# A change to a kernel

A Trainium2 kernel in raw Bass. Each change is traced through the code before it is run; then its result is given, and at the end why.

## The inputs

From the reference program:

~~~python
D_MODEL = 1024
BATCH = 1
SEQ = 512
DEPTH = 2
ATT_HEADS = 8
ATT_KV_HEADS = 2
HEAD_DIM = 64
IDX_HEADS = 8
IDX_DIM = 64
TOPK_MAX = 256
Q_BLOCK = 128
ROPE_THETA = 10000.0
RWKV_HEADS = 4
RWKV_HEAD = 64
RWKV_DECAY_LORA = 32
RWKV_A_LORA = 32
RWKV_MV_LORA = 32
RWKV_GATE_LORA = 64
RWKV_GN_EPS = 64e-5
GDN_HEADS = 4
GDN_HEAD = 64
GDN_CONV = 4
GDN_CHUNK = 64
D_FF = 2816
NORM_EPS = 1e-6
ATT_W = ATT_HEADS * HEAD_DIM
KV_W = ATT_KV_HEADS * HEAD_DIM
RWKV_W = RWKV_HEADS * RWKV_HEAD
GDN_W = GDN_HEADS * GDN_HEAD
MIX_W = ATT_W + RWKV_W + GDN_W
ATT_SPLITS = (ATT_W, KV_W, KV_W, IDX_HEADS * IDX_DIM, IDX_DIM, IDX_HEADS)
RWKV_SPLITS = (RWKV_W, RWKV_W, RWKV_W, RWKV_DECAY_LORA, RWKV_A_LORA, RWKV_GATE_LORA)
GDN_SPLITS = (GDN_W, GDN_W, GDN_W, GDN_W, GDN_HEADS, GDN_HEADS)
RWKV_IN = sum(RWKV_SPLITS)
GROUP_SPLITS = (sum(ATT_SPLITS), RWKV_IN, sum(GDN_SPLITS))
IN_W = sum(GROUP_SPLITS)
GRID_W = 64
CTX_LEN = 256
N_EVEN = (DEPTH + 1) // 2
N_ODD = DEPTH // 2
def setup_inputs(seed=0):
    out = dict(first_inputs(seed))
    for name, value in second_inputs(seed + 1).items():
        if name != "x":
            out[name + "_2"] = value
    return out
def setup_inputs(seed=0):
    import zlib
    import numpy as np
    out = dict(_drawn_inputs(seed))
    spreads = {}
    factors = {'att_q_norm': 8.0,
     'att_k_norm': 8.0,
     'rwkv_a0': 3.08,
     'rwkv_gn_w': 5.625,
     'rwkv_gn_b': 5.206,
     'rwkv_v0': 8.0,
     'rwkv_v_down': 7.233,
     'rwkv_v_up': 7.099,
     'gdn_o_norm': 4.679,
     'ctx_2': 6.401,
     'ada_b_2': 2.751,
     'norm1_g_2': 2.783,
     'norm2_g_2': 4.311,
     'q_norm_g_2': 8.0,
     'kv_norm_g_2': 8.0,
     'q_gain_2': 8.0,
     'k_gain_2': 8.0}
    for name, (base, spread) in spreads.items():
        noise = np.random.default_rng([zlib.crc32(name.encode()), seed]).standard_normal(out[name].shape)
        drawn = base * np.exp(spread * noise) if base else spread * noise
        out[name] = __import__('jax').numpy.asarray(drawn.astype(out[name].dtype))
    for name, factor in factors.items():
        out[name] = (out[name] * factor).astype(out[name].dtype)
    return out
~~~

## The kernel

This version passes the check below. Parts that the changes do not touch are left out, as marked.

~~~python
from contextlib import ExitStack
import numpy as np
import concourse.bass as bass
from concourse import mybir
P = 128
T = 512
D = 1024
KD = D // P
FF = 2816
NF = FF // P
DEPTH = 2
TB = T // P
CTX = 256
TK = T + CTX
HD = 64
QKD = 96
NORM_EPS = 1e-6
RING = 4
FFN_ORDER = (7, 4, 5, 6, 0, 1, 2, 3)
# ... lines 20 to 28 left out
PHASES = []
# ... lines 30 to 34 left out
BASE = {}
N_TILES = 0
for _name, _n in PHASES:
    BASE[_name] = N_TILES
    N_TILES += _n
assert N_TILES % RING == 0
ADA_TILES = DEPTH * 6 * KD
ADA_PER_FFN = ADA_TILES // 4
# ... lines 43 to 57 left out
CONSTS = [("ident", P), ("ones", P), ("ones_head", P), ("rot", P), ("cos", T), ("sin", T), ("strict", P), ("incl", P),
          ("causal_neg", P), ("decay_neg", P), ("sel_pair", 2 * P), ("sel_head", 4 * P), ("eps", 4), ("levels", N_LEVELS * P)]
CONSTS_2 = [("rot2", P), ("cos2", T), ("sin2", T)]
CONST_AT = {}
# ... lines 62 to 70 left out
EPS_NORM, EPS_L2, EPS_GN, EPS_ONE = range(4)
GN_EPS = 64e-5
# ... lines 73 to 76 left out
ROW_WI, ROW_B, ROW_A = 0, 32, 64
DECAY = float(np.exp(-0.5))
def build_program(nc, io, out):
    run = [n for n, _ in PHASES]
    last_tile = max(BASE[n] + dict(PHASES)[n] for n in run)
    stream_tiles = -(-last_tile // RING) * RING
    with ExitStack() as ctx:
        def sb(name, shape, dt=F32):
            return ctx.enter_context(nc.sbuf_tensor(name, shape, dt))
        S = {}
        def sem(*names):
            for name in names:
                S[name] = ctx.enter_context(nc.semaphore(name))
        x = sb("x", [P, KD, T])
        consts = sb("consts", [P, N_CONSTS - SMALL_LEVEL * P])
        masks = sb("masks", [P, 62])
        params = sb("params", [P, N_PARAMS])
# ... lines 94 to 100 stand in the diff
        gmod = sb("gmod", [P, 2, KD])
        stat = sb("stat", [P, 200])
        lora = sb("lora", [P, DEPTH, 2 * P])
# ... lines 104 to 114 left out
        with ExitStack() as ffn_scope:
            a_hi = ffn_scope.enter_context(nc.sbuf_tensor("a_hi", [P, NF, T], F32R))
            a_lo = ffn_scope.enter_context(nc.sbuf_tensor("a_lo", [P, NF, T], F32R))
            ada_raw = ffn_scope.enter_context(nc.sbuf_tensor("ada_raw", [P, 2, TILE], F32))
        with ExitStack() as mla_scope:
            def rounded(name, shape):
                return mla_scope.enter_context(nc.sbuf_tensor(name, shape, F32R))
# ... lines 122 to 128 left out
        mem = sb("mem", [P, 48, T])
        ps = ctx.enter_context(nc.psum_tensor("ps", [P, 8, T], F32))
        def const(name, lo=0, n=P):
            return consts[:, CONST_AT[name] + lo:CONST_AT[name] + lo + n]
        def param(name, c=0, n=1):
            return params[:, PARAM_AT[name] + c:PARAM_AT[name] + c + n]
        def cond_rows(n):
            rows = [sq[:, :, :].rearrange("p s t -> p (s t)")]
            if n == 0:
                rows.append(mem[:, 2 * NF - 2:2 * NF, :].rearrange("p s t -> p (s t)"))
            return rows
        def eps(which):
            return const("eps", which, 1)
# ... lines 142 to 147 left out
        def att_unit(m):
            return {1: U_MISC, 11: U_V}.get(m, m)
# ... lines 150 to 172 left out
        HALF = T // 2
# ... lines 174 to 196 left out
        RAW_NEXT = {"ffn0": "att_in0", "mix_out0": "ffn1", "ffn1": "ffn2", "ffn2": "att_in1", "mix_out1": "ffn3"}
        RAW = {after: name for name, after in RAW_NEXT.items()}
        def raw_parts(name):
            if RAW[name].startswith("ffn"):
                return h_hi, h_lo
            return a_lo[:, 6:6 + KD, :], a_lo[:, 6 + KD:6 + 2 * KD, :]
        def raw_order(name):
            return FFN_ORDER if RAW[name].startswith("ffn") else tuple(range(KD))
        def raw_gain(name, k):
            n = int(name[-1])
            return param("ffn_g" if name.startswith("ffn") else "mix_g", KD * n + k)
        def raw_rstd(name):
            return mem[:, 27 if name.startswith("ffn") else 47, :]
# ... lines 210 to 245 left out
            return ada[:, which, q:q + KD]
        x_loaded = [ctx.enter_context(nc.semaphore(f"x_loaded{s}")) for s in range(2)]
        w_loaded = [ctx.enter_context(nc.semaphore(f"w_loaded{s}")) for s in range(RING)]
# ... lines 249 to 255 stand in the diff
        sem("proj_out", "rot_ready", "roped", "head_sq", "head_sum", "head_std", "head_inv", "head_spread", "head_done")
        sem("wi_ready", "v_ready", "v_out", "index_ready", "relu_ready", "score_added", "bonus_taken")
        sem("s_ready", "max_ready", "p_ready", "p_turned", "pt_out", "pv_done", "o_taken", "ot_ready", "y_att_out")
        sem("shifted", "lora_in", "lora_ready", "gates_ready", "decay_in", "decay_ready", "kk_in", "vf_moved", "vd_ready", "vd_out",
            "vu_ready", "v_gate", "bonus_in", "bonus_sum", "rwkv_ready", "turned", "turned_out")
        sem("conv_ready", "conv_act", "sp_in", "sp_exp", "sp_ln", "g_ready", "beta_ready", "g_turned", "g_taken", "spread_ready", "spread_taken", "eg_ready", "dt_ready",
            "kd_ready", "gdn_ready")
        sem("gram_ready", "gram_taken", "small_ready", "diagonal_ready", "diagonal_spread", "t1_ready", "t1_out", "dx_ready", "merged16", "merged32", "merged64", "a_gram_ready", "a_gram_out",
            "r_ready", "r_out", "u_ready", "u_out", "y_ready", "y_out", "s_next", "s_out")
        sem("mean_ready", "centred")
        sem("ctx_loaded", "consts2_loaded", "ctx_sq", "ctx_sum", "ctx_std", "ctx_f", "ctx_hi", "ctx_ready", "ctx_out",
# ... lines 267 to 269 left out
        block = ctx.enter_context(nc.Block())
        @block.sync
        def _(sp):
            first, last = 2 * P, CONST_AT["eps"]
            half = KD // 2
            x_t = io["x_t"].rearrange("(k p) t -> p k t", p=P)
            sp.dma_start(x[:, 0:half, :], x_t[:, 0:half, :]).then_inc(x_loaded[0], 16)
            sp.dma_start(consts[:, 0:first], io["consts"][:, 0:first]).then_inc(S["basics_loaded"], 16)
            levels, merge = CONST_AT["levels"], CONST_AT["levels"] + SMALL_LEVEL * P
            sp.dma_start(consts[:, last:levels], io["consts"][:, last:levels]).then_inc(S["basics_loaded"], 16)
# ... lines 280 to 304 left out
        def _(act):
            seen = {}
            def due(name, n=1):
                seen[name] = seen.get(name, 0) + n
                return seen[name]
            def link(ins):
                ins.then_inc(S["act_order"], 1)
                act.wait_ge(S["act_order"], due("act_order"))
            def round_tile(t, i=None, step=RING):
                if i is None and t >= stream_tiles:
                    return
                turn = t // RING + 1
                act.wait_ge(w_loaded[t % RING], 16 * turn if i is None else 16 * i + 16 * turn)
                nc.scalar.activation(w_hi[:, t % RING, :], w_raw[:, t % RING, :], ACT.Copy).then_inc(S["w_hi_ready"], 1)
            def square_x(n, k, updates):
                if updates:
# ... lines 321 to 344 stand in the diff
                        act.wait_ge(S["raw_used"], due("raw_used"))
# ... lines 346 to 353 stand in the diff
                    if not updates and 3 <= n < 5:
# ... lines 355 to 366 stand in the diff
                        square_x(k - 1, k - 1, updates + 1)
                        if after:
                            raise_raw(after, k - 1)
                seen["raw_early"] = KD - 2
                seen["early"] = KD - 2
                seen["late_tiles"] = [base + KD - 1 + 4]
            def round_h(chunks, shift=None):
                for n, k in enumerate(chunks):
                    act.wait_ge(S["hf_ready"], due("hf_ready"))
                    if shift is None:
                        ins = nc.scalar.activation(h_hi[:, k, :], sil[:, n % 2, :], ACT.Copy)
                    else:
                        ins = nc.scalar.activation(h_hi[:, k, :], sil[:, n % 2, :], ACT.Identity, bias=shift(k))
# ... lines 380 to 385 stand in the diff
                if raw:
# ... lines 387 to 400 stand in the diff
                        act.wait_ge(S["a_ready"], NF * n + 2 * i + (j + 1))
# ... lines 402 to 407 stand in the diff
                            round_tile(base + 4 + 2 * j, i)
                            round_tile(base + 5 + 2 * j, i)
                        if n < 4:
                            act.wait_ge(S["ada_used"], ADA_PER_FFN * n + 2 * i + (j + 1))
                            act.dma_start(ada_raw[:, 1 - j, :], io["ada_tiles"][2 * i + (ADA_PER_FFN * n + j + 1)]).then_inc(ada_loaded[1 - j], 16)
                        act.wait_ge(S["af_ready"], NF * n + 2 * i + (j + 3))
                        nc.scalar.activation(a_hi[:, 2 * i + j, :], sil[:, j, :], ACT.Copy).then_inc(S["a_hi_ready"], 1)
# ... lines 415 to 418 left out
                if n < 4:
                    act.wait_ge(S["ada_used"], ADA_PER_FFN * n + NF + 1)
# ... lines 421 to 424 left out
                with act.Fori(0, 2) as i:
                    for r in range(RING):
                        round_tile(down + 6 + r, i)
                for t in range(down + 10, down + 13):
                    round_tile(t + 4)
# ... lines 430 to 435 stand in the diff
                        for c in range(KD // 2):
                            raise_raw(after, FFN_ORDER[c])
                    seen["early"] = seen["raw_early"] = KD // 2
# ... lines 439 to 443 left out
            def head_roots(bank, chunks, scale, which_eps):
                act.wait_ge(S["head_sum"], due("head_sum"))
                n = 2 * TB * chunks
                nc.scalar.activation(head_tok[:, 0:n], ps[:, bank, 0:n], ACT.Sqrt, scale=scale, bias=eps(which_eps)).then_inc(S["head_std"], 1)
            def attention(l, order, updates):
                base = BASE[f"att_in{l}"]
                norm_raw(f"att_in{l}", updates)
                def index_relus(p):
                    n = INDEX_PAIRS[p][0]
                    w = (n + 1) * P
                    for x in range(2):
                        i = due("relu") - 1
                        act.wait_ge(S["index_ready"], i + 1)
                        if i >= 2:
                            act.wait_ge(S["score_added"], i - 1)
                        nc.scalar.activation(mem[:, 43 + x, 0:w], ps[:, 5 + x, 0:w], ACT.Relu).then_inc(S["relu_ready"], 1)
                for m in range(ATT_TILES):
                    act.wait_ge(S["w_used"], base + m + 1)
                    nc.scalar.activation(mem[:, att_unit(m), :], ps[:, 4 + m if m < 2 else m % 2, :], ACT.Copy).then_inc(S["proj_out"], 1)
                    if m >= 2:
                        round_tile(base + m + 4)
                    done = due("proj_out")
                    if U_K <= m < U_K + 5:
                        act.wait_ge(S["proj_out"], done)
                        nc.scalar.activation(mem[:, 33 + m - U_K, :], mem[:, m, :], ACT.Square).then_inc(S["head_sq"], 1)
# ... lines 469 to 471 left out
                for m in range(REC_TILES):
# ... lines 473 to 478 left out
                    nc.scalar.activation(rec_out(m), ps[:, m % 2, :], ACT.Copy).then_inc(S["proj_out"], 1)
                    if m == 0:
                        act.wait_ge(S["v_ready"], l + 1)
                        nc.scalar.activation(mem[:, 45, :], ps[:, 7, :], ACT.Copy).then_inc(S["v_out"], 1)
# ... lines 483 to 760 left out
            updates, order = 0, range(KD)
            for name in run:
                l = int(name[-1]) if name[-1].isdigit() else None
                if name.startswith("ffn"):
                    ffn(l, order, updates, (lambda k: ada_col(l - 4, 3, k)) if l >= 4 else None)
                    updates, order = updates + 1, FFN_ORDER
# ... lines 767 to 770 left out
                if name.startswith("mix_out"):
                    recurrences(l, updates)
                    updates, order = updates + 1, range(KD)
                if name == "mla_out":
                    mla(order, updates)
                    updates, order = updates + 1, range(KD)
                if name == "fourier_out":
                    fourier(order, updates)
                    updates, order = updates + 1, range(KD)
        @block.vector
        def _(dve):
            seen = {}
            def due(name, n=1):
                seen[name] = seen.get(name, 0) + n
                return seen[name]
            def link(ins):
                ins.then_inc(S["dve_order"], 1)
                dve.wait_ge(S["dve_order"], due("dve_order"))
            def split_h(chunks, make, shift=None):
                todo, before = None, seen.get("h_hi_ready", 0)
                for n, k in enumerate(list(chunks) + [None]):
                    if k is not None:
                        if n >= 2:
                            dve.wait_ge(S["h_ready"], before + n - 1)
                        make(k, sil[:, n % 2, :]).then_inc(S["hf_ready"], 1)
                    if todo is not None:
                        dve.wait_ge(S["h_hi_ready"], due("h_hi_ready"))
                        slot, hi = sil[:, (n - 1) % 2, :], h_hi[:, todo, :].bitcast(F32)
                        if shift is None:
                            ins = nc.vector.tensor_tensor(h_lo[:, todo, :], slot, hi, ALU.subtract)
                        else:
# ... lines 802 to 826 stand in the diff
                raw = ada_raw[:, r, :]
                at = 2 * i + (ADA_PER_FFN * n + r)
                column = slice(at, at + 1) if isinstance(i, int) else bass.ds(at, 1)
# ... lines 830 to 832 left out
                nc.vector.scalar_tensor_tensor(raw, raw, 1.0, cond_rows(n)[0], ALU.mult, ALU.mult, accum_out=ada[:, 0, column]).then_inc(S["ada_used"], 1)
            def ffn(n, gain, shift, gate):
                name = f"ffn{n}"
                base, raw, after = BASE[name], name in RAW, RAW_NEXT.get(name)
                norm_x(gain, shift, name if raw else None)
                both = ADA_CTX // 2 if n == 0 else 0
                if n < 4:
                    seen["cond_ready"] = seen.get("cond_ready", 0) + len(cond_rows(n))
                def activations(i, conditions):
                    for j in range(2):
                        if raw and isinstance(i, int) and j == 0:
                            dve.wait_ge(S["h_ready"], seen["h_hi_ready"])
                            dve.wait_ge(S["w_used"], base + 2)
                            nc.vector.tensor_tensor(sil[:, 0, :], ps[:, 0, :], raw_rstd(name), ALU.mult).then_inc(S["raw_scaled"], 1)
                            dve.wait_ge(S["silu_ready"], NF * n + 1)
                            link(nc.vector.tensor_tensor(sil[:, 0, :], sil[:, 0, :], ps[:, 1, :], ALU.mult))
                            nc.vector.tensor_tensor(sil[:, 0, :], sil[:, 0, :], raw_rstd(name), ALU.mult).then_inc(S["af_ready"], 1)
                        else:
                            dve.wait_ge(S["silu_ready"], NF * n + 2 * i + (j + 1))
                            nc.vector.tensor_tensor(sil[:, j, :], sil[:, j, :], ps[:, 2 * j + 1, :], ALU.mult).then_inc(S["af_ready"], 1)
                        dve.wait_ge(S["a_hi_ready"], NF * n + 2 * i + (j + 1))
                        nc.vector.tensor_tensor(a_lo[:, 2 * i + j, :], sil[:, j, :], a_hi[:, 2 * i + j, :].bitcast(F32),
# ... lines 855 to 864 left out
                if n < 4:
                    for j in range(ADA_PER_FFN - NF):
                        ada_tile(n, j, NF // 2, 1)
                    lo = ADA_PER_FFN * n
                    dve.wait_ge(S["ada_used"], lo + ADA_PER_FFN + 1)
# ... lines 870 to 873 left out
                for half in (1, 0):
                    for d, k in enumerate(FFN_ORDER[4 - 4 * half:8 - 4 * half]):
                        if d < 3:
                            dve.wait_ge(S["down_added"], 3 * (NF * n + (NF // 2) * (2 - half) - 1) + d + 1)
# ... lines 878 to 883 stand in the diff
                seen["raw_early"] = KD // 2
            nc.vector.memset(stat[:, 0:100], 0.0).then_inc(S["af_ready"], 2)
# ... lines 886 to 888 left out
            for loaded in x_loaded:
                dve.wait_ge(loaded, 16)
            def rope(unit, cos, sin, rows=slice(0, P), temp=38):
# ... lines 892 to 896 left out
                nc.vector.tensor_tensor(mem[rows, unit, :], mem[rows, unit, :], t, ALU.add).then_inc(S["roped"], 1)
# ... lines 898 to 903 left out
            def attention(l):
# ... lines 905 to 909 left out
                first = seen.get("proj_out", 0)
                dve.wait_ge(S["proj_out"], first + 2)
                rstd = raw_rstd(f"att_in{l}")
# ... lines 913 to 949 left out
                for s in range(7):
                    if s < 5:
                        gain = param(f"att_k{l}" if s == 0 else f"att_q{l}")
# ... lines 953 to 988 left out
                                ins = V.tensor_tensor_scan(mem[:, 4 + c, blk(n)], const("ones"), mem[:, c, blk(n)], 0.0, ALU.mult, ALU.add)
# ... lines 990 to 1099 left out
                    ins = V.tensor_tensor_scan(g[:, blk(n)], const("ones")[ROW_A:ROW_A + 4, :], s[:, blk(n)], 0.0, ALU.mult, ALU.add)
# ... lines 1101 to 1159 left out
            def substitute(steps):
                V = nc.vector
                for t in steps:
                    w = 16 - t
                    row, product = (buf.rearrange("p h c -> p (h c)")[:, 0:8 * w].rearrange("p (h c) -> p h c", h=8) for buf in (C_ROW, C_PROD))
# ... lines 1165 to 1178 left out
            def core_step(l, n):
# ... lines 1180 to 1182 left out
                half = slice(0, HALF), slice(HALF, T)
# ... lines 1184 to 1230 left out
            def post(l):
# ... lines 1232 to 1235 left out
                V.scalar_tensor_tensor(y, ps[:, 0:2, :], -1.0 / HD, y, ALU.mult, ALU.add).then_inc(S["centred"], 1)
# ... lines 1237 to 1249 left out
                def make(k, slot):
                    if k < 6:
                        return V.tensor_tensor(slot, y[:, k - 4, :], mem[:, 43 + k - 4, :], ALU.mult)
                    return V.tensor_tensor(slot, o[:, k - 6, :], mem[:, U_Z + k - 6, :], ALU.mult)
                split_h(range(4, KD), make)
                base = BASE[f"mix_out{l}"]
# ... lines 1256 to 1261 stand in the diff
            def modulate(layer, part, gain, which=0, slot=0):
                link(nc.vector.scalar_tensor_tensor(gmod[:, slot, :], ada_cols(layer, part + 1, which), 1.0, gain, ALU.add, ALU.mult))
            def add_gated(base, layer):
# ... lines 1265 to 1270 stand in the diff
                modulate(0, 0, param("mix_g", 2 * KD, KD), 1, 1)
                norm_x(lambda k: gmod[:, 0, k:k + 1], lambda k: ada_col(0, 0, k))
                dve.wait_ge(S["ctx_std"], 1)
# ... lines 1274 to 1284 left out
                dve.wait_ge(S["proj_out"], due("proj_out", 6))
# ... lines 1286 to 1393 left out
        def _(pe):
            seen = {}
            def due(name, n=1):
                seen[name] = seen.get(name, 0) + n
                return seen[name]
# ... lines 1399 to 1408 left out
            def first_tiles(t, banks=(0, 1), order=range(KD)):
                pe.wait_ge(S["w_lo_ready"], t + 2)
                for n, k in enumerate(order):
                    pe.wait_ge(S["h_hi_ready"], due("h_ready"))
                    for r in range(2):
                        block, slot = slice(k * P, (k + 1) * P), (t + r) % RING
# ... lines 1415 to 1417 left out
                    for r in range(2):
                        block, slot = slice(k * P, (k + 1) * P), (t + r) % RING
# ... lines 1420 to 1436 stand in the diff
                for j in range(TB):
# ... lines 1438 to 1470 stand in the diff
                    linear_tile(ps[:, 2 * j + 1, :], base + 2 * j + 1, i)
                pe.wait_ge(S["af_ready"], NF * n + 1)
                if raw:
                    raw_tiles(name, (0, 1))
                    pe.wait_ge(S["af_ready"], NF * n + 2)
                    first_tiles(base + 2, (2, 3), raw_order(name))
                else:
                    first_tiles(base)
                    up_pair(0, 1)
# ... lines 1480 to 1495 left out
                for half in (1, 0):
                    if half == 0:
# ... lines 1498 to 1506 stand in the diff
            pe.wait_ge(S["basics_loaded"], 48)
            def head_sums(chunks, bank, column=0):
                for c, chunk in enumerate(chunks):
# ... lines 1510 to 1526 left out
            def attention(l):
                base = BASE[f"att_in{l}"]
                first = seen.get("proj_out", 0)
                rot0 = seen.get("rot", 0)
                def rot(unit):
# ... lines 1532 to 1534 left out
                    nc.tensor.matmul(ps[:, 2 + r % 2, :], const("rot"), mem[:, unit, :], start=True, stop=True).then_inc(S["rot_ready"], 1)
# ... lines 1536 to 1539 left out
                def index_scores(p):
# ... lines 1541 to 1544 left out
                    if done:
                        pe.wait_ge(S["relu_ready"], done)
                    for x in range(2):
                        rows = slice(HD * x, HD * x + HD)
                        nc.tensor.matmul(ps[:, 5 + x, 0:(n + 1) * P], mem[rows, U_QI + c, blk(n)], mem[rows, U_KI, 0:(n + 1) * P],
                                         start=True, stop=True).then_inc(S["index_ready"], 1)
                raw_tiles(f"att_in{l}", (4, 5))
                first_tiles(base + 2, (0, 1), raw_order(f"att_in{l}"))
                for m in range(4, ATT_TILES):
                    pe.wait_ge(S["proj_out"], first + m - 1)
                    linear_tile(ps[:, m % 2, :], base + m)
                    if m == 4:
                        pe.wait_ge(S["raw_evened"], l + 1)
# ... lines 1558 to 1569 left out
                first = seen["proj_out"]
                head0 = seen.get("head_done", 0)
                for m in range(REC_TILES):
                    pe.wait_ge(S["proj_out"], first + m - 1)
                    linear_tile(ps[:, m % 2, :], base + m)
                    if m == 0:
                        pe.wait_ge(S["proj_out"], first)
# ... lines 1577 to 1750 left out
            def core_step(l, n):
# ... lines 1752 to 1758 left out
                last = n - 1
                tm = lambda u, hh: mem[:, u, last * P + HD * hh:last * P + HD * hh + HD]
                both = lambda u: mem[:, u, blk(last)]
                slot = lambda ru, hh, j: ru[:, P * j + HD * hh:P * j + HD * hh + HD]
# ... lines 1763 to 1866 left out
            def post(l):
# ... lines 1868 to 1874 left out
                base = BASE[f"mix_out{l}"]
                out_tiles(base)
            def out_tiles(base, order=range(KD)):
# ... lines 1878 to 1892 stand in the diff
                    ins = nc.tensor.matmul(ps[:, 6, 0:CTX], const("ones"), ctx_sq[:, k, :], start=(k == 0), stop=(k == KD - 1))
                ins.then_inc(S["ctx_sum"], 1)
                for m in range(2, 6):
                    pe.wait_ge(S["proj_out"], first + m - 1)
# ... lines 1897 to 1903 left out
                pe.wait_ge(S["proj_out"], first + 6)
# ... lines 1905 to 1916 left out
                                    ins = nc.tensor.matmul(ps[:, 4, at:at + 1], chunk[:, blk(n)], const("ones", 0, 1), start=(c == 0), stop=(c == len(chunks) - 1))
# ... lines 1918 to 1937 left out
                        ins = nc.tensor.matmul(ps[:, 6, n:n + 1], wide[i % 2][0:QKD, blk(n)], const("ones", 0, 1)[0:QKD, :], start=True, stop=True)
# ... lines 1939 to 2024 left out
            def mla_outputs_turn():
                pe.wait_ge(S["o_taken"], due("o_taken"))
                pe.wait_ge(S["y_att_out"], due("ot") - 1)
                for c in range(4):
# ... lines 2029 to 2035 stand in the diff
                    g, n = i // 4, i % 4
                    if n == 0:
# ... lines 2038 to 2085 left out
    both = np.stack([g, u], 1).reshape(2 * NF, P, TILE)
    d = down.reshape(NF // 2, 2, P, 2, 4 * P).transpose(3, 0, 2, 1, 4)[::-1].reshape(NF, P, TILE)
    return [both, d]
def _mix_in_columns():
    zero = [3280]
    run = lambda at, n: list(range(at, at + n))
# ... lines 2092 to 2101 left out
def _tile_stream(a):
# ... lines 2103 to 2111 left out
    run = lambda at, n: list(range(at, at + n))
# ... lines 2113 to 2163 left out
def _consts():
# ... lines 2165 to 2167 left out
    half = HD // 2
# ... lines 2169 to 2177 left out
    row = np.where((p >= ROW_B) & (p < ROW_B + 4), p - ROW_B, np.where((p >= ROW_A) & (p < ROW_A + 4), p - ROW_A, -1))
    c["sel_pair"] = np.concatenate([row == 2 * n + q // HD for n in range(2)], 1)
    c["sel_head"] = np.concatenate([(row == h) & (q >= 0) for h in range(4)], 1)
    c["eps"] = np.tile(np.array([[NORM_EPS, L2_EPS, GN_EPS, 1.0]]), (P, 1))
    first = np.concatenate([np.asarray(c[n], f32) for n, _ in CONSTS], 1)
# ... lines 2183 to 2193 left out
def kernel(**inputs):
# ... lines 2195 to 2212 left out
    io = {n: nc.dram_tensor("in_" + n, v.shape, mybir.dt.from_np(v.dtype), kind="ExternalInput").ap() for n, v in arrays.items()}
# ... lines 2214 to 2217 left out
~~~

## The check

Each version is built for the chip and then run in the instruction-level simulator with its race detector on. The run must end, and the outputs must be finite and agree with the reference within bounds. A version can fail by a data race, a semaphore race, a deadlock, NaN or inf, wrong values, a read of memory that it has not written, or a refusal by the build. The simulator fills memory that was never written with NaN and refuses most reads of bytes that still belong to an earlier tile.

## Change 1, to the kernel above

~~~diff
--- before.py
+++ after.py
@@ -94,7 +94,10 @@
         w_hi = sb("w_hi", [P, RING, TILE], F32R)
         sil = sb("sil", [P, 2, T])
         sq = sb("sq", [P, 2, T])
-        squares = (sq[:, 0, :], sq[:, 1, :], sil[:, 0, :], sil[:, 1, :])
+        squares = (sq[:, 1, :], sil[:, 0, :], sil[:, 1, :])
+        square_sum = sq[:, 0, :]
+        def square_slot(n):
+            return squares[(n - 1) % len(squares)] if n else square_sum
         rtok = sb("rtok", [P, TB])
         head_tok = sb("head_tok", [P, 96])
         ada = sb("ada", [P, 2, ADA_TILES])
@@ -249,7 +252,7 @@
         ada_loaded = [ctx.enter_context(nc.semaphore(f"ada_loaded{s}")) for s in range(2)]
         sem("basics_loaded", "consts_loaded", "w_hi_ready", "w_lo_ready", "w_used", "out_stored")
         sem("sq_ready", "ss_ready", "std_ready", "rtok_ready", "rstd_ready", "hf_ready", "h_hi_ready", "h_ready", "x_ready")
-        sem("raw_hi", "raw_lo", "raw_used", "raw_scaled", "raw_evened")
+        sem("sq_added", "raw_hi", "raw_lo", "raw_used", "raw_scaled", "raw_evened")
         sem("silu_ready", "af_ready", "a_hi_ready", "a_ready", "down_added")
         sem("cond_loaded", "cond_ready", "ada_used")
         sem("dve_order", "act_order")
@@ -321,24 +324,32 @@
                     act.wait_ge(S["x_ready"], KD * (updates - 1) + n + 1)
                 else:
                     act.wait_ge(x_loaded[k // (KD // 2)], 16)
-                if due("sq_slot") > len(squares):
-                    act.wait_ge(S["ss_ready"], seen["sq_slot"] - len(squares))
-                nc.scalar.activation(squares[n % len(squares)], x[:, k, :], ACT.Square).then_inc(S["sq_ready"], 1)
+                norms = seen.get("norms", 0)
+                if n == 0 and norms:
+                    act.wait_ge(S["ss_ready"], norms)
+                if n > len(squares):
+                    act.wait_ge(S["sq_added"], (KD - 2) * norms + n - len(squares))
+                nc.scalar.activation(square_slot(n), x[:, k, :], ACT.Square).then_inc(S["sq_ready"], 1)
+            def load_sqrt():
+                nc.scalar.activation(rtok[:, 0:1], eps(EPS_ONE), ACT.Sqrt)
             def raise_raw(name, k):
                 nc.scalar.activation(raw_parts(name)[0][:, k, :], x[:, k, :], ACT.Copy, scale=raw_gain(name, k)).then_inc(S["raw_hi"], 1)
             def norm_raw(name, updates):
                 order, base = raw_order(name), BASE[name]
-                for n in range(seen.pop("early"), KD):
+                early, todo = seen.pop("early"), order[seen.pop("raw_early"):]
+                for n in range(early, KD):
                     square_x(n, order[n], updates)
-                todo = order[seen.pop("raw_early"):]
-                for k in todo[:len(todo) // 2]:
-                    raise_raw(name, k)
-                act.wait_ge(S["ss_ready"], seen["sq_slot"])
+                    if early + 2 == KD:
+                        raise_raw(name, todo[n - early])
+                if early + 2 < KD:
+                    for k in todo:
+                        raise_raw(name, k)
+                act.wait_ge(S["ss_ready"], due("norms"))
                 nc.scalar.activation(rtok[:, :], ps[:, 7, 0:TB], ACT.Sqrt, scale=1.0 / D, bias=eps(EPS_NORM)).then_inc(S["std_ready"], 1)
-                for k in todo[len(todo) // 2:]:
-                    raise_raw(name, k)
                 for t in seen.pop("late_tiles"):
                     round_tile(t)
+                if name.startswith("ffn") and int(name[-1]) < 4:
+                    load_cond(int(name[-1]))
                 for n, k in enumerate(order):
                     act.wait_ge(S["hf_ready"], due("hf_ready"))
                     if n < KD - 1:
@@ -346,8 +357,8 @@
                     else:
                         act.wait_ge(S["w_used"], base + 2)
                     nc.scalar.activation(h_hi[:, k, :], sil[:, n % 2, :], ACT.Copy).then_inc(S["h_hi_ready"], 1)
-                    if n in (4, 6):
-                        round_tile(base + 4 + (n - 4) // 2)
+                    if n in (4, KD - 1):
+                        round_tile(base + 4 + n // (KD - 1))
             def norm_x(order, updates, between=None, shift=None):
                 for n in range(seen.pop("early", 0), KD):
                     square_x(n, order[n], updates)
@@ -355,12 +366,13 @@
                         round_tile(n - 3)
                 if between:
                     between()
-                act.wait_ge(S["ss_ready"], seen["sq_slot"])
+                act.wait_ge(S["ss_ready"], due("norms"))
                 nc.scalar.activation(rtok[:, :], ps[:, 7, 0:TB], ACT.Sqrt, scale=1.0 / D, bias=eps(EPS_NORM)).then_inc(S["std_ready"], 1)
                 for t in seen.pop("late_tiles"):
                     round_tile(t)
                 round_h(range(KD), shift)
             def round_out(base, updates, after=None):
+                load_sqrt()
                 for k in range(KD - 1):
                     round_tile(base + k + 4)
                     if k:
@@ -380,6 +392,15 @@
                     ins.then_inc(S["h_hi_ready"], 1)
             def load_ada(q):
                 act.dma_start(ada_raw[:, q % 2, :], io["ada_tiles"][q]).then_inc(ada_loaded[q % 2], 16)
+            def load_cond(n):
+                for c, row in enumerate(cond_rows(n)):
+                    act.dma_start(row, io["cond"][c].partition_broadcast(P)).then_inc(S["cond_loaded"], 16)
+                    due("cond_loaded", 16)
+                load_ada(ADA_PER_FFN * n)
+            def silu_cond(n):
+                act.wait_ge(S["cond_loaded"], seen["cond_loaded"])
+                for row in cond_rows(n):
+                    nc.scalar.activation(row, row, ACT.Silu).then_inc(S["cond_ready"], 1)
             def ffn(n, order, updates, shift=None):
                 name = f"ffn{n}"
                 base, raw, after = BASE[name], name in RAW, RAW_NEXT.get(name)
@@ -387,14 +408,9 @@
                     norm_raw(name, updates)
                 else:
                     norm_x(order, updates, shift=shift)
-                if n < 4:
-                    for c, row in enumerate(cond_rows(n)):
-                        act.dma_start(row, io["cond"][c].partition_broadcast(P)).then_inc(S["cond_loaded"], 16)
-                        loaded = due("cond_loaded", 16)
-                    load_ada(ADA_PER_FFN * n)
-                    act.wait_ge(S["cond_loaded"], loaded)
-                    for row in cond_rows(n):
-                        nc.scalar.activation(row, row, ACT.Silu).then_inc(S["cond_ready"], 1)
+                if n < 4 and not raw:
+                    load_cond(n)
+                    silu_cond(n)
                 def pairs(i):
                     for j in range(2):
                         from_raw = raw and isinstance(i, int) and j == 0
@@ -402,6 +418,8 @@
                         if from_raw:
                             act.wait_ge(S["raw_scaled"], due("raw_scaled"))
                             nc.scalar.activation(sil[:, 0, :], sil[:, 0, :], ACT.Silu).then_inc(S["silu_ready"], 1)
+                            if n < 4:
+                                silu_cond(n)
                         else:
                             act.wait_ge(S["w_used"], base + 4 * i + (2 * j + 2))
                             nc.scalar.activation(sil[:, j, :], ps[:, 2 * j, :], ACT.Silu).then_inc(S["silu_ready"], 1)
@@ -430,6 +448,7 @@
                 if n < 2 * DEPTH + 1:
                     if n < 4:
                         act.wait_ge(S["ada_used"], ADA_PER_FFN * (n + 1) + 1)
+                    load_sqrt()
                     for c in range(KD // 2):
                         square_x(c, FFN_ORDER[c], updates + 1)
                     if after:
@@ -802,25 +821,34 @@
                             ins = nc.vector.scalar_tensor_tensor(h_lo[:, todo, :], slot, shift(todo), hi, ALU.add, ALU.subtract)
                         ins.then_inc(S["h_ready"], 1)
                     todo = k
+            def add_square(n):
+                if n == 0:
+                    return
+                dve.wait_ge(S["sq_ready"], KD * seen.get("std_ready", 0) + n + 1)
+                if n > 1:
+                    dve.wait_ge(S["sq_added"], due("sq_added"))
+                else:
+                    due("sq_added", int("sq_added" in seen))
+                nc.vector.tensor_tensor(square_sum, square_sum, square_slot(n), ALU.add).then_inc(S["sq_added"], 1)
             def lower_raw(name, k):
                 hi, lo = raw_parts(name)
                 dve.wait_ge(S["raw_hi"], due("raw_hi"))
                 nc.vector.scalar_tensor_tensor(lo[:, k, :], x[:, k, :], raw_gain(name, k), hi[:, k, :].bitcast(F32), ALU.mult, ALU.subtract).then_inc(S["raw_lo"], 1)
             def norm_x(gain, shift=None, raw=None):
                 todo = raw_order(raw)[seen.pop("raw_early"):] if raw else ()
-                for k in todo[:len(todo) // 2]:
+                for k in todo:
                     lower_raw(raw, k)
+                if not seen.get("std_ready"):
+                    for n in range(1, KD - 1):
+                        add_square(n)
                 dve.wait_ge(S["std_ready"], due("std_ready"))
                 nc.vector.reciprocal(rtok[:, :], rtok[:, :]).then_inc(S["rtok_ready"], 1)
-                for k in todo[len(todo) // 2:]:
-                    lower_raw(raw, k)
                 dve.wait_ge(S["rstd_ready"], due("rstd_ready"))
-                rstd = raw_rstd(raw) if raw else ps[:, 7, :]
+                def make(k, slot):
+                    return nc.vector.scalar_tensor_tensor(slot, x[:, k, :], gain(k), ps[:, 7, :], ALU.mult, ALU.mult)
+                split_h(raw_order(raw) if raw else range(KD), make, shift)
                 if raw:
-                    link(nc.vector.tensor_copy(rstd, ps[:, 7, :]))
-                def make(k, slot):
-                    return nc.vector.scalar_tensor_tensor(slot, x[:, k, :], gain(k), rstd, ALU.mult, ALU.mult)
-                split_h(raw_order(raw) if raw else range(KD), make, shift)
+                    link(nc.vector.tensor_copy(raw_rstd(raw), ps[:, 7, :]))
             def ada_tile(n, r, i, conditions):
                 dve.wait_ge(S["cond_ready"], seen["cond_ready"])
                 dve.wait_ge(ada_loaded[r], 16 * i + 16 * (ADA_PER_FFN // 2 * n + 1))
@@ -878,6 +906,11 @@
                         else:
                             dve.wait_ge(S["w_used"], base + 2 * NF + (NF // 2) * (2 - half))
                         nc.vector.scalar_tensor_tensor(x[:, k, :], ps[:, k, :], gate(k), x[:, k, :], ALU.mult, ALU.add).then_inc(S["x_ready"], 1)
+                        if half == 0 and d and n < 2 * DEPTH + 1:
+                            add_square(d + 3)
+                    if half and n < 2 * DEPTH + 1:
+                        for d in range(KD // 2):
+                            add_square(d)
                     if half and after:
                         for k in FFN_ORDER[0:KD // 2]:
                             lower_raw(after, k)
@@ -1256,6 +1289,7 @@
                 for k in range(KD):
                     dve.wait_ge(S["w_used"], base + k + 1)
                     V.tensor_tensor(x[:, k, :], x[:, k, :], ps[:, (k - 1) % KD, :], ALU.add).then_inc(S["x_ready"], 1)
+                    add_square(max(k - 1, 0))
                     if 0 < k < KD - 1:
                         lower_raw(RAW_NEXT[f"mix_out{l}"], k - 1)
                 seen["raw_early"] = KD - 2
@@ -1265,6 +1299,7 @@
                 for k in range(KD):
                     dve.wait_ge(S["w_used"], base + k + 1)
                     nc.vector.scalar_tensor_tensor(x[:, k, :], ps[:, (k - 1) % KD, :], ada_col(layer, 2, k), x[:, k, :], ALU.mult, ALU.add).then_inc(S["x_ready"], 1)
+                    add_square(max(k - 1, 0))
             def mla():
                 V = nc.vector
                 modulate(0, 0, param("mix_g", 2 * KD, KD))
@@ -1420,17 +1455,19 @@
                         ins = nc.tensor.matmul(ps[:, banks[r], :], w_hi[:, slot, block], h_lo[:, k, :], start=False, stop=(n == KD - 1), skip_group_check=True)
                         if n == KD - 1:
                             ins.then_inc(S["w_used"], 1)
-            def sum_chunk(n):
-                pe.wait_ge(S["sq_ready"], due("sq_ready"))
-                for j in range(TB):
-                    ins = nc.tensor.matmul(ps[:, 7, j:j + 1], squares[n % len(squares)][:, j * P:(j + 1) * P], const("ones", 0, 1),
-                                           start=(n == 0 and j == 0), stop=(n == KD - 1), skip_group_check=True)
+            def sum_squares():
+                norms = due("norms")
+                for last, chunk in enumerate((square_sum, square_slot(KD - 1))):
+                    if last:
+                        pe.wait_ge(S["sq_ready"], KD * norms)
+                    else:
+                        pe.wait_ge(S["sq_added"], (KD - 2) * norms)
+                    for j in range(TB):
+                        ins = nc.tensor.matmul(ps[:, 7, j:j + 1], chunk[:, j * P:(j + 1) * P], const("ones", 0, 1),
+                                               start=(last == 0 and j == 0), stop=(last == 1), skip_group_check=True)
                 ins.then_inc(S["ss_ready"], 1)
-                seen["early"] = n + 1
-            def sum_squares():
-                for n in range(seen.get("early", 0), KD):
-                    sum_chunk(n)
-                seen["early"] = 0
+            def norm_sums():
+                sum_squares()
                 spread_rstd()
             def spread_rstd():
                 pe.wait_ge(S["rtok_ready"], due("rtok_ready"))
@@ -1438,33 +1475,34 @@
                     ins = nc.tensor.matmul(ps[:, 7, j * P:(j + 1) * P], rtok[:, j:j + 1].to_broadcast([P, P]), const("ident"), start=True, stop=True)
                 ins.then_inc(S["rstd_ready"], 1)
             def raw_tiles(name, banks):
-                (hi, lo), t = raw_parts(name), BASE[name]
-                for n in range(seen.get("early", 0), KD - 1):
-                    sum_chunk(n)
+                (hi, lo), t, order = raw_parts(name), BASE[name], raw_order(name)
+                sums_at = 3 if RAW[name].startswith("ffn") else 1
+                first = seen.get("raw_chunk", 0)
+                due("raw_chunk", KD)
                 pe.wait_ge(S["w_lo_ready"], t + 2)
-                for n, k in enumerate(raw_order(name)):
-                    block = slice(k * P, (k + 1) * P)
-                    pe.wait_ge(S["raw_hi"], due("raw_chunk"))
-                    for r in range(2):
+                for r in range(2):
+                    for n, k in enumerate(order):
+                        block = slice(k * P, (k + 1) * P)
+                        if r == 0:
+                            pe.wait_ge(S["raw_hi"], first + n + 1)
                         nc.tensor.matmul(ps[:, banks[r], :], w_hi[:, (t + r) % RING, block], hi[:, k, :], start=(n == 0), stop=False, skip_group_check=True)
                         nc.tensor.matmul(ps[:, banks[r], :], w_lo[:, (t + r) % RING, block], hi[:, k, :], start=False, stop=False, skip_group_check=True)
-                    pe.wait_ge(S["raw_lo"], seen["raw_chunk"])
-                    for r in range(2):
+                        if r == 0:
+                            pe.wait_ge(S["raw_lo"], first + n + 1)
                         ins = nc.tensor.matmul(ps[:, banks[r], :], w_hi[:, (t + r) % RING, block], lo[:, k, :], start=False, stop=(n == KD - 1), skip_group_check=True)
                         if n == KD - 1:
                             ins.then_inc(S["w_used"], 1)
-                    if n < KD - 1:
-                        ins.then_inc(S["raw_used"], 1)
-                    if n == 0:
-                        sum_chunk(KD - 1)
-                        seen["early"] = 0
-                    if n == 2:
-                        spread_rstd()
+                        elif r:
+                            ins.then_inc(S["raw_used"], 1)
+                        if r == 0 and n == sums_at:
+                            sum_squares()
+                        if r == 0 and n == sums_at + 2:
+                            spread_rstd()
             def ffn(n):
                 name = f"ffn{n}"
                 base, raw = BASE[name], name in RAW
                 if not raw:
-                    sum_squares()
+                    norm_sums()
                 def up_pair(i, j):
                     pe.wait_ge(S["af_ready"], NF * n + 2 * i + (j + 1))
                     linear_tile(ps[:, 2 * j, :], base + 2 * j, i)
@@ -1498,9 +1536,6 @@
                         pe.wait_ge(S["af_ready"], NF * n + NF + 2)
                     for pair in range(LONE_PAIRS):
                         down_tile(half, pair)
-                    if half == 0 and n < 2 * DEPTH + 1:
-                        for c in range(KD // 2):
-                            sum_chunk(c)
                     with pe.Fori(0, (NF // 2 - LONE_PAIRS) // RING) as i:
                         for r in range(RING):
                             down_tile(half, LONE_PAIRS + r, i)
@@ -1878,15 +1913,13 @@
                 first_tiles(base, (7, 0), order)
                 for k in range(2, KD):
                     linear_tile(ps[:, k - 1, :], base + k)
-                    if k >= 3:
-                        sum_chunk(k - 3)
             def linear_ctx(bank, t):
                 for k in range(KD):
                     products(bank, t % RING, k * P, hc_hi[:, k, :], hc_lo[:, k, :], k == 0, k == KD - 1)
             def mla():
                 base = BASE["mla_in"]
                 first = seen["proj_out"]
-                sum_squares()
+                norm_sums()
                 first_tiles(base)
                 pe.wait_ge(S["ctx_sq"], 1)
                 for k in range(KD):
@@ -2029,7 +2062,7 @@
                     ins = nc.tensor.transpose(ps[:, 7, blk(c)], mem2[:, O_MLA, blk(c)], const("ident"))
                 ins.then_inc(S["ot_ready"], 1)
             def fourier():
-                sum_squares()
+                norm_sums()
                 t = BASE["dft_group"]
                 pe.wait_ge(S["w_lo_ready"], t + 1)
                 for i in range(16):
~~~

### Trace

1. Hunks in order.
- Buffers: `squares` shrinks to sq1, sil0, sil1. sq0 becomes `square_sum`. `square_slot(n)`: 0→sq0; 1,4,7→sq1; 2,5→sil0; 3,6→sil1.
- Semaphore `sq_added` is new.
- ACT `square_x`: waits become `ss_ready` ≥ norms and `sq_added`. `load_sqrt` writes rtok column 0. `norm_raw` raises all raw chunks before its `ss_ready` wait, and calls `load_cond`. A round moves from n=6 to n=7.
- ACT ffn: `load_cond` and `silu_cond` are split; for raw, the Silu of cond comes after the first silu.
- DVE: `add_square`; `norm_x` lowers all todo first, reads `ps[:, 7, :]` directly, and copies rstd last. Calls of `add_square` appear in the ffn tail, mix post and `add_gated`.
- PE: `sum_chunk` is gone. `sum_squares` makes two chunks into bank 7, once per norm. `raw_tiles` puts r outside, with sums at n=3 or n=1. The `sum_chunk` calls in the half-0 tail and in `out_tiles` are removed.

2. Does the running sum count right? In norm 0, n=1 calls `due("sq_added", 0)`, which leaves 0; n=2 waits ≥1; n=6 waits ≥5 and its add makes 6. In norm 1, n=1 sets 6 with no wait and makes 7; n=2 waits ≥7. PE waits `(KD - 2) * norms` = 6, then 12. The counts agree. n=1 needs `sq_ready` ≥ 8·std+2, which covers ACT's squares 0 and 1.

3. Can a square overwrite a slot still wanted? n=4 goes to sq1 and waits 6·norms+1, the add of chunk 1. n=7 goes to sq1 and waits 6·norms+4, the add of chunk 4. n=0 waits `ss_ready` ≥ norms, and that increment follows PE's reads of sq0 and sq1. Closed by `act.wait_ge(S["sq_added"], (KD - 2) * norms + n - len(squares))`.

4. Do the callers cover n=1..6? Mix: `add_square(max(k - 1, 0))` for k=0,1 returns, k=2→1, k=7→6. Ffn: half 1 gives 0..3; half 0 with d=1,2,3 gives 4,5,6. The first norm loops `range(1, KD - 1)`. Each is complete.

5. Is there a cycle in the mix tail? DVE at k=7 waits for square 6, which ACT makes in `norm_raw` from `x_ready` of k=6, already given. ACT's square 7 needs `x_ready` of k=7, raised before that add. Then the two raises, then `ss_ready`. PE's sums at n=1 need only those. DVE lowers the last two before `std_ready`, and the spread at n=3 needs raw chunks up to 4, lowered in the loop. No cycle. For an ffn predecessor, sums at n=3 need raw chunks 1..4, and chunks 5 and 6, needed before the spread at n=5, are raised before ACT waits. No cycle either.

6. Cond rows: `load_cond` writes sq after `act.wait_ge(S["ss_ready"], due("norms"))`. PE has read sq0 and sq1 by then, and DVE's adds precede PE's read. `silu_cond` comes in pair 0 before the ACT waits on later `ada_used`; DVE's `cond_ready` wait lies after that silu. That closes it.

7. rtok: `load_sqrt` writes column 0 after ACT has passed the previous norm's `hf_ready`, which follows the `rstd_ready` that PE raises after reading rtok. Ordered.

8. Now the removed waits. Old `raw_tiles` began with `for n in range(seen.get("early", 0), KD - 1): sum_chunk(n)`, whose `sq_ready` waits reached square 6, hence `x_ready` of seven chunks, before any matmul with `start=(n == 0)` touched `banks`. The new body waits only `w_lo_ready` ≥ t+2 and `raw_hi` ≥ first+1 before its first matmul. Who then holds PE off a bank that DVE has not yet read?

9. att_in after ffn: banks (4,5). These are chunks 4 and 5, of half 1 (FFN_ORDER 7,4,5,6). The first `raise_raw` follows `square_x` 0..3, which wait for all four half-1 `x_ready`. DVE has read bank 4, so `raw_hi` orders it.

10. ffn1 and ffn3 after mix_out: banks (0,1), read by DVE at k=1 and k=2. `raw_hi` ≥ first+1 covers only k=0, which read bank 7. But tile base+9 = t+1 is rounded by ACT at k=5 of `round_out`, after `square_x(3)`, which waits for `x_ready` of k=3. If w_lo is made from w_hi, as its name and the wait suggest (its producer is left out), `w_lo_ready` ≥ t+2 covers banks 0 and 1.

11. ffn2 after ffn1: `raw_tiles(name, (0, 1))`, with `raw_parts` h_hi and h_lo. Half 0 of ffn1's down leaves chunks 0..3 in banks 0..3, and DVE reads them with `scalar_tensor_tensor(x[:, k, :], ps[:, k, :], ...)`. At r=0, n=0, PE writes bank 0 with start=True. Its waits are:
- `af_ready` ≥ 22·2+1 = 45. The counter starts at 2, so ffn1's activations bring it to 46 before half 0 finishes.
- `raw_hi` ≥ first+1: chunk 7, raised from half 1 before half 0 ends. It says nothing of chunk 0.
- `w_lo_ready` ≥ t+2: tiles down+22 and down+23. Their rounding waits on `w_loaded`, that is on weight slots released by PE's tiles down+18 and down+19, not on x.

12. Could ACT's rounding sit behind a square of half 0? Squares 4..7 are issued only in `norm_raw` (early = 4). The tiles t and t+1 cannot be among those rounded after them in `late_tiles`, since that loop follows `ss_ready`, which PE gives only after passing `w_lo_ready` ≥ t+2. So they are rounded before `norm_raw`; lines 439 to 443 are not printed, but the printed `round_tile` waits on nothing from DVE.

13. Is there another edge from DVE's bank-0 read to PE? Its increment is `x_ready`, which ACT consumes for square 4; PE meets that first through `sq_added` in `sum_squares()`, at n == 3 of r=0, after bank 0 has taken four chunks. The DVE wait on `down_added` goes the other way. The removed half-0 `sum_chunk(c)` covered squares 0..3 only. Bank 1, at r=1, is safe, being after the sums; bank 0 is not. The Trainium skill's PSUM page says engines must be guarded per bank and quadrant, and that the hardware raises a collision instead of stalling. PE's last down matmuls on banks 1 to 3 may give DVE time, but time is no edge.

14. Bank 7 elsewhere: sums follow `sq_added` of six adds, which follows DVE's reads of that bank in both tails. The late rstd copy reads bank 7 while PE is on other banks. No trouble there.

15. Weighing: counts, slots and waits of the new sum hold. The fault found is PE's start matmul into bank 0 for ffn2, unordered with DVE's read of the same bank for chunk 0 of ffn1, since the leading sum waits were removed. A race detector should report it whatever the timing. The remaining doubt is the unprinted w_lo producer. The forecast is a data race.

Verdict before the run: it fails with a data race (chance of passing: 21 in 100).

### Result

The version failed with a data race.

~~~text
PsumBankConflict: PSUM bank conflict (core 0): PE WRITE(ps) and the earlier DVE READ(ps) both use PSUM bank 0, partitions 0-31, and nothing orders them: the earlier instruction is DVE instruction #958 and engine PE is only synchronized with DVE instructions through #950.
Prior Instruction I-4818 : DVE TensorScalarPtr wait:S[down_added]>=130 out=[dt.float32@x_set:[[4096, 128], [1, 512]]] in=[dt.float32@ps_set:[[4096, 128], [1, 512]], 0.5, dt.float32@x_set:[[4096, 128], [1, 512]]] op0=AluOpType.mult reverse0=False op1=AluOpType.add reverse1=False apply_transpose=False is_tensor_scalar_addr=False is_scalar_tensor_tensor=True is_tensor_tensor_scan=False negate_second_output=False  update:S[x_ready]++1
Current Instruction I-11224 :  PE Matmult wait:S[raw_hi]>=17 out=[dt.float32@ps_set:[[4096, 128], [1, 512]]] in=[dt.float32r@h_hi_set+3584:[[4096, 128], [1, 512]], dt.float32r@w_hi_set+3968:[[4096, 128], [1, 128]]] start_tensor_calc=True stop_tensor_calc=False tile_size=(128, 128) tile_position=(0, 0) 
  Fil
~~~

## Trying a fix

Step 11 found it. `down_added`>=130 belongs to DVE #958, chunk 0's bank-0 read; `raw_hi`>=17 belongs to PE's start matmul and orders only through #950, chunk 6's read. PE needs ffn1's fifth `x_ready`, count 21. The message is cut at "Fil".

~~~diff
--- before.py
+++ after.py
@@ -1510,4 +1510,5 @@
                 pe.wait_ge(S["af_ready"], NF * n + 1)
                 if raw:
+                    pe.wait_ge(S["x_ready"], KD * (seen["norms"] - 1) + KD // 2 + 1)
                     raw_tiles(name, (0, 1))
                     pe.wait_ge(S["af_ready"], NF * n + 2)
~~~

Before ffn2 `norms` is 3 on PE, so the wait asks for 8 * 2 + 5 = 21, the increment of the bank-0 read. Bank 1 stays behind the sums. For ffn1 and ffn3 counts 13 and 29 cover banks 7 and 0 to 3. DVE's updates need only down tiles already issued, so no cycle shows. The risk is a second fault in later phases, partly unprinted, that this one hid. Chance of passing: 83 in 100.

The patched version passed the check.

The run confirms that the `x_ready` wait orders the bank-0 read before PE's start matmul and that no further fault shows; the patched version was not run on a chip. This cures the fault. Its cost is that ffn2's raw matmuls may no longer begin before that read. The forecast's "counts 13 and 29" is false for ffn3: `norms` is 5 there, so the count is 37. Its sentence that DVE's updates need only down tiles is too short: ffn1 and ffn3 follow `mix_out` tiles, and DVE also passes `add_square` and `lower_raw`, which wait on ACT; none of those printed waits needs PE's raw matmuls of the coming phase, so no cycle follows. For ffn1 and ffn3 the wait covers two reads more than banks 0 and 1 need; no run tested those waits alone.

## Why change 1 failed

The deciding rule is the check's own: accesses by two engines to one PSUM bank and the same partitions need an edge. The Trainium skill's PSUM page agrees: the hardware does not arbitrate, and an overlap raises `PSUM_COLLISION` and spoils data. Before the change, the opening loop's waits for squares 4 to 6 brought in `x_ready` of chunks 0 to 2. A chip is exposed; whether the two overlap there was not run.

The trace in hindsight. Steps 8, 11 and 13 decided it: the removed waits were listed, then ffn2's first matmul was found with no edge from DVE's read of chunk 0.

Recounted and holding: 46 on `af_ready`, sq1 reused by chunks 4 and 7, 6 adds per norm, sums at n == 3 after four chunks.

Step 5 gives ACT's order after `mix_out` wrongly: the raise of chunk 6 comes between squares 6 and 7, not after both. Its finding of no cycle does not turn on this.

Step 10 rested on the unseen w_lo producer. Steps 11 and 12 also assumed it and the unprinted weight loader. The result settles that doubt for ffn2: nothing through the weights ordered the bank-0 read. For ffn1 after mix_out the w_lo producer is still not printed, but PE had passed that point before the reported conflict, which fits step 10. In the patched version the wait before `raw_tiles` covers banks 7 and 0 to 3 there, so ffn1 and ffn3 no longer rest on that producer for these banks.

To carry over. When waits on PE are removed or moved later, list which accesses of other engines to PSUM banks they ordered. For each caller and each bank, check that some remaining chain of waits before PE's first matmul into that bank covers the last such access to it.
